# A change to a kernel

A Trainium2 kernel in Tile. Each change is traced through the code before it is run; then its result is given, and at the end why.

## The inputs

From the reference program:

~~~python
D_MODEL = 1024
BATCH = 1
SEQ = 1024
DEPTH = 2
DEC_BATCH = 8
DEC_SEQ = 4
PAST_LEN = 8192
PAGE_SIZE = 128
HEAD_DIM = 64
N_HEADS = D_MODEL // HEAD_DIM
N_GLA = (5 * N_HEADS) // 16
N_RET = (5 * N_HEADS) // 16
N_RWKV = N_HEADS - N_GLA - N_RET
MIX_WIDTH = N_HEADS * HEAD_DIM
RWKV_W = N_RWKV * HEAD_DIM
GLA_DK = HEAD_DIM // 2
GLA_K = N_GLA * GLA_DK
GLA_V = N_GLA * HEAD_DIM
RET_W = N_RET * HEAD_DIM
LORA_W = max(32, int(round(1.8 * D_MODEL ** 0.5 / 32)) * 32)
LORA_A = max(32, int(round(1.8 * D_MODEL ** 0.5 / 32)) * 32)
LORA_G = max(32, int(round(0.6 * D_MODEL ** 0.8 / 32)) * 32)
GLA_LORA = 16
GLA_GATE_NORM = 16.0
CHUNK = 64
D_FF = ((8 * D_MODEL // 3 + 127) // 128) * 128
CONV_W = 3
ALPHA = (2 * DEPTH) ** 0.25
BETA = (8 * DEPTH) ** -0.25
RWKV_GN_EPS = 64e-5
LN_EPS = 1e-5
RMS_EPS = 1e-6
ROPE_BASE = 10000.0
RWKV_SIZES = (RWKV_W, RWKV_W, RWKV_W, LORA_W, LORA_A, LORA_G)
RWKV_COLS = sum(RWKV_SIZES)
GLA_COLS = sum(GLA_SIZES)
~~~

The reference program's inputs, by name, type and shape:

~~~text
x_prompt: float32 [1, 1024, 1024]
x_sample: float32 [8, 4, 1024]
state_rwkv: float32 [2, 8, 6, 64, 64]
state_shift: float32 [2, 8, 1440]
state_gla: float32 [2, 8, 5, 32, 64]
state_ret: float32 [2, 8, 5, 64, 64]
state_conv: float32 [2, 8, 2, 5632]
w_in: float32 [2, 1024, 3696]
rwkv_mu: float32 [2, 1440]
rwkv_w0: float32 [2, 384]
rwkv_bw: float32 [2, 64, 384]
rwkv_a0: float32 [2, 384]
rwkv_ba: float32 [2, 64, 384]
rwkv_bg: float32 [2, 160, 384]
rwkv_kk: float32 [2, 384]
rwkv_ka: float32 [2, 384]
rwkv_rk: float32 [2, 6, 64]
rwkv_lnw: float32 [2, 384]
rwkv_lnb: float32 [2, 384]
gla_bgk: float32 [2, 16, 160]
gla_bgk_b: float32 [2, 160]
gla_norm_w: float32 [2, 64]
w_out: float32 [2, 1024, 1024]
ln1_g: float32 [2, 1024]
ln1_b: float32 [2, 1024]
ln2_g: float32 [2, 1024]
ln2_b: float32 [2, 1024]
ffn_up: float32 [2, 1024, 5632]
ffn_conv_w: float32 [2, 3, 5632]
ffn_conv_b: float32 [2, 5632]
ffn_down: float32 [2, 2816, 1024]
~~~

## The kernel

This version passes the check below. Parts that the changes do not touch are left out, as marked.

~~~python
import math
from contextlib import ExitStack
import numpy as np
import concourse.bass as bass
import concourse.tile as tile
from concourse import mybir
from concourse._compat import with_exitstack
F32 = mybir.dt.float32
F32R = mybir.dt.float32r
AF = mybir.ActivationFunctionType
ALU = mybir.AluOpType
PSUM = bass.MemoryType.PSUM
DRAM = bass.MemoryType.DRAM
P = 128
DEPTH = 2
D = 1024
KD = D // P
SEQ = 1024
NSEQ = 8
NSTEP = 4
NS = NSEQ * NSTEP
T = SEQ + NS
PAST = 8192
D_FF = 2816
NJ = D_FF // P
ALPHA = (2 * DEPTH) ** 0.25
NPAIR = 3
NA = 3 + 3 * NPAIR
GW = 320
EXPM05 = math.exp(-0.5)
NB = ((0, 384), (384, 384), (768, 288))
TT = [(t // 3, (t % 3) * P, P) for t in range(6)] + [(2, NS, P), (2, NS + P, P), (2, 0, NS)]
TS = 8
PP_MU, PP_W0, PP_A0, PP_KK, PP_KA, PP_RK = 0, 12, 15, 18, 21, 24
PP_LN = 27
PP_CV = 59
NPP = PP_CV + 4 * 2 * NJ
PB_LNW, PB_LNB, PB_GNW, PB_BGK = 0, 384, 768, 832
NPB = 992
# ... lines 40 to 48 stand in the diff
@with_exitstack
def step_kernel(ctx: ExitStack, tc: tile.TileContext, xT, wA, wB, wO, wU, wD, pp, pb, lora, bg, bgk, shT, cvT, srw, sgl, srt,
                cst, rot, yT, o_rwp, o_shp, o_glp, o_rtp, o_cvp, o_rws, o_gls, o_rts, depth=DEPTH):
    nc = tc.nc
    V, A, G, TE = nc.vector, nc.scalar, nc.gpsimd, nc.tensor
    def pool(name, bufs=1, space=None, stack=ctx):
        kw = {} if space is None else {"space": space}
        return stack.enter_context(tc.tile_pool(name=name, bufs=bufs, reuse_waits="tile", **kw))
# ... lines 57 to 59 left out
    dp = pool("dp", 1, DRAM)
# ... lines 61 to 63 left out
    def C(name, rows=P, r0=0):
        o, w = CS[name]
        return cs[r0:r0 + rows, o:o + w]
    ident = C("id")
    def eps(i, rows=P):
        o = CS["eps"][0] + i
        return cs[:rows, o:o + 1]
# ... lines 71 to 73 left out
    def weight(ap, shape, name):
        n = int(np.prod(shape))
        raw = wp.tile([P, 1024], F32, tag="wr", name=name + "r", bufs=2)
        h = wp.tile([P, 1024], F32R, tag="wh", name=name + "h", bufs=3)
        lo = wp.tile([P, 1024], F32R, tag="wl", name=name + "l", bufs=3)
        nc.sync.dma_start(raw[:, :n].rearrange("p (a b) -> p a b", a=shape[0]), ap)
        split(h[:, :n], lo[:, :n], raw[:, :n])
        return (h[:, :n].rearrange("p (a b) -> p a b", a=shape[0]), lo[:, :n].rearrange("p (a b) -> p a b", a=shape[0]))
    def mm3(ps, lh, ll, rh, rl, first, last):
        TE.matmul(ps, lh, rh, start=first, stop=False)
        TE.matmul(ps, lh, rl, start=False, stop=False)
        TE.matmul(ps, ll, rh, start=False, stop=last)
# ... lines 86 to 89 left out
    def gemm_ch(w, xs, n, name):
        ps = pg.tile([P, 512], F32, tag="g", name=name)[:, :NB[n][1]]
        wh, wl = w
        xh, xl = xs[n]
        for k in range(KD):
            mm3(ps, wh[:, k], wl[:, k], xh[k], xl[k], k == 0, k == KD - 1)
        return ps
    resid = [None] * 3
    ydram = dp.tile([9, P, D], F32, name="ydram")
    xdram = dp.tile([KD, P, T], F32, name="xdram")
    xs = []
    with tc.tile_pool(name="x0", bufs=3, reuse_waits="tile") as x0:
# ... lines 102 to 108 left out
    for l in range(depth):
# ... lines 110 to 114 left out
        def pc(i, rows=P, r0=0):
            return ppt[r0:r0 + rows, i:i + 1]
        mstk = ExitStack()
        mp = mstk.enter_context(tc.tile_pool(name=f"mp{l}", bufs=1, reuse_waits="tile"))
        pm = mstk.enter_context(tc.tile_pool(name=f"pm{l}", bufs=4, space=PSUM, reuse_waits="tile"))
        rstk = ExitStack()
        rp = rstk.enter_context(tc.tile_pool(name=f"rp{l}", bufs=1, reuse_waits="tile"))
        def pmt(name):
            return pm.tile([P, 512], F32, tag="m", name=name)
        pbt = mp.tile([P, NPB], F32, name="pbt")
# ... lines 125 to 127 left out
        bgt = mp.tile([P, 2, 384], F32, name="bgt")
# ... lines 129 to 134 left out
        nsh = mp.tile([P, NA, 9], F32, name="nsh")
# ... lines 136 to 140 left out
        def dvc(i, rows=P, r0=0):
            return dv[r0:r0 + rows, i:i + 1]
        def evac_p(ps, n, m, prev, tag, bufs):
            if n < 2:
                p = rp.tile([P, 385], F32, tag=tag, name=f"p{m}_{n}", bufs=bufs)
                if n == 0:
                    G.memset(p[:, 0:1], 0.0)
                else:
                    A.copy(p[:, 0:1], prev[:, 384:385])
                A.copy(p[:, 1:385], ps)
            else:
                p = rp.tile([P, 385], F32, tag=tag, name=f"p{m}_{n}", bufs=bufs)
                s = p[:, 0:40].rearrange("p (b t) -> p b t", b=8)
                G.tensor_copy(s[:, :, 0], sht[:, m])
                A.copy(p[:, 40:41], prev[:, 384:385])
                A.copy(s[:, :, 1:5], ps[:, 0:NS].rearrange("p (b t) -> p b t", b=8))
                A.copy(p[:, 41:297], ps[:, NS:288])
                G.tensor_copy(nsh[:, m, 0:1], p[:, 296:297])
                G.tensor_copy(nsh[:, m, 1:9], s[:, :, 4])
            return p
        def regions(p, n):
            if n < 2:
                return [(p[:, 1:385], p[:, 0:384], 0, 384)]
            s = p[:, 0:40].rearrange("p (b t) -> p b t", b=8)
# ... lines 165 to 171 stand in the diff
                A.activation(tv, prev[:rows], AF.Copy, scale=pc(PP_MU + m, rows))
                o = dst(a, b)
                cu = cur[:rows]
                if len(o.shape) == 3 and len(cu.shape) == 2:
                    cu = cu.rearrange("p (c t) -> p c t", t=o.shape[2])
                    tv = tv.rearrange("p (c t) -> p c t", t=o.shape[2])
                elif len(cu.shape) == 3 and len(o.shape) == 2:
                    o = o.rearrange("p (b t) -> p b t", b=8)
                V.scalar_tensor_tensor(o, cu, dvc(m, rows), tv, ALU.mult, ALU.add)
        twx, sg0, sg1, gkT = [], [], [], []
        for m in range(3):
            w = weight(wA[l, m], (KD, P), f"wA{m}")
            prev = None
# ... lines 185 to 191 stand in the diff
                mix(p, n, m, lambda a, b: t[:rows, a:b], rows)
                if m == 0:
                    A.activation(t[0:64], t[0:64], AF.Tanh)
                    twx.append(t)
                else:
                    A.activation(t[:rows], t[:rows], AF.Tanh, scale=0.5)
                    V.tensor_scalar(t[:rows], t[:rows], 0.5, 0.5, ALU.mult, ALU.add)
                    (sg0 if m == 1 else sg1).append(t)
                if m == 2:
                    A.copy(t[32:48], ps[32:48])
                    gkT.append(t)
# ... lines 203 to 237 stand in the diff
            za = pmt("za")
            TE.matmul(za[:, :W], lorat[64:128, js], twx[n][64:128], start=True, stop=True)
            lw = tmp("lw")[:, :W]
            A.activation(lw, zw[:, :W], AF.Tanh, bias=dvc(12 + j), scale=0.5)
            ta = tmp("ta")[:, :W]
            A.activation(ta, za[:, :W], AF.Tanh, bias=dvc(15 + j), scale=0.5)
            V.tensor_scalar(lw, lw, -0.5 * EXPM05, -0.5 * EXPM05, ALU.mult, ALU.add)
            L = tmp("L")[:, :W]
            V.tensor_tensor_scan(L, C("scan") if n < 2 else C("scan2"), lw, 0.0, ALU.mult, ALU.add)
            pi = tmp("pi")[:, :W]
            A.activation(pi, L, AF.Exp, scale=-1.0)
            for q in parts:
                G.memset(q["p"][:, :, 0:1], 1.0)
                A.activation(q["p"][:, :, 1:], dn(L, q), AF.Exp)
            sq = tmp("sq", "lw")[:, :W]
            A.activation(sq, k[:, :W], AF.Square, scale=pc(PP_KK + j))
            ss = pmt("ss")
# ... lines 255 to 463 stand in the diff
        def group_units(gi):
            us = []
            for a, b in ((0, 3), (3, 6), (6, 8)):
                us.append((a, b) + weight(wB[l, gi, :, a:b], (b - a, GW), f"wB{gi}_{a}"))
            return us
        def gemm_tok(us, tt):
            n, o, rows = TT[tt]
            ps = pg.tile([P, 512], F32, tag="g", name="gt")
            xh, xl = xs[n]
            for a, b, wh, wl in us:
                for k in range(a, b):
                    mm3(ps[:, 0:GW], xh[k][:, o:o + P], xl[k][:, o:o + P], wh[:, k - a], wl[:, k - a], k == 0, k == KD - 1)
            return ps[:rows, 0:GW]
        def hv(x):
            return x.rearrange("p (h v) -> p h v", v=64)
        def finish(op, tt, rows, nw, dst):
            w = op.shape[1]
            nh = w // 64
            sq = gp_.tile([P, GW], F32, tag="rsq", name="rsq", bufs=2)[:rows, :w]
# ... lines 483 to 490 stand in the diff
        def gate(us, ob, col):
            for tt, (n, o, rows) in enumerate(TT):
                ps = gemm_tok(us, tt)
                th = gp_.tile([P, GW], F32, tag="th", name="th", bufs=2)[:rows]
                A.activation(th, ps, AF.Tanh, scale=0.5)
                V.scalar_tensor_tensor(th, th, 1.0, ps, ALU.add, ALU.mult)
                y = gp_.tile([P, GW], F32, tag="yg", name="yg", bufs=2)[:rows]
                V.scalar_tensor_tensor(y, th, 0.5, ob[tt], ALU.mult, ALU.mult)
                nc.sync.dma_start(ydram[tt, :rows, col:col + GW], y)
        lg = gp_.tile([P, 9, 160], F32, name="lg")
        for tt, (n, o, rows) in enumerate(TT):
            z = pmt(f"z{tt}")
            TE.matmul(z[:rows, 0:160], gkT[n][32:48, o:o + rows], bgkt[32:48], start=True, stop=True)
            V.tensor_tensor(lg[:rows, tt], z[:rows, 0:160], pbt[:rows, PB_BGK:PB_BGK + 160], ALU.add)
        le = gp_.tile([P, 3, 160], F32, tag="le", name="le")
        for a, b, rows in ((0, 3, P), (3, 6, P), (6, 8, P), (8, 9, NS)):
# ... lines 507 to 526 left out
        for tt in [TS] + list(range(8)):
            n, o, rows = TT[tt]
            smp = tt == TS
            ps = gemm_tok(us, tt)
            bp = pmt("bp")
# ... lines 532 to 546 left out
            tp = pmt("gtp")
# ... lines 548 to 560 left out
            at = gp_.tile([P, 5, P], F32, tag="at", name="at", bufs=2)[:rows, :, :rows]
            mk = C("smask" if smp else "glamask", rows)
            for g0, g1 in ((0, 4), (4, 5)):
                sp = pmt("gsp")
# ... lines 565 to 574 left out
            if smp:
# ... lines 576 to 579 left out
                for h in range(5):
                    hs, iq, g = hq(h)
# ... lines 582 to 586 left out
                for i, (g0, g1, pr_) in enumerate(((0, 4, P), (4, 5, 32))):
                    up = pmt("gup")
# ... lines 589 to 625 left out
        for pi in range(2):
# ... lines 627 to 630 left out
            for tt in [TS] + list(range(8)):
# ... lines 632 to 664 left out
                at = gp_.tile([P, 5, P], F32, tag="at", name="at", bufs=2)[:rows, :nh, :rows]
                mk = C("smask" if smp else "retmask", rows)
                sp = pmt("rsp")
# ... lines 668 to 676 left out
                gs = sorted({h // 2 for h in heads})
                if smp:
# ... lines 679 to 683 left out
                    for i, h in enumerate(heads):
                        hs, iq, _, g = hx(h)
# ... lines 686 to 690 left out
                    for g in gs:
                        g_ = P if g < 2 else 64
                        up = pmt("rup")
# ... lines 694 to 704 left out
                else:
                    for i, h in enumerate(heads):
                        hs, iq, _, g = hx(h)
                        TE.matmul(op[:, i * 64:(i + 1) * 64], qT[hs, iq], sr[hs, g], start=False, stop=i == nh - 1)
                    up = pmt("rup")
                    for h in heads:
                        _, _, hs, g = hx(h)
# ... lines 712 to 726 left out
        fp = fstk.enter_context(tc.tile_pool(name=f"fp{l}", bufs=1, reuse_waits="tile"))
        pf = fstk.enter_context(tc.tile_pool(name=f"pf{l}", bufs=4, space=PSUM, reuse_waits="tile"))
        ysx = [xtiles("y", n) for n in range(3)]
        for tt in (0, 1, 2, 3, 4, 5, TS, 6, 7):
# ... lines 731 to 733 left out
            for g in range(2):
                tp = pf.tile([P, 512], F32, tag="d", name="ytp")[:, 0:4 * rows].rearrange("p (k t) -> p k t", k=4)
# ... lines 736 to 741 left out
        def layer_norm(n, acc, gcol, out_split, name):
            o, W = NB[n]
            s1 = fp.tile([P, 384], F32, tag="s1", name="s1", bufs=2)[:, :W]
            s2 = fp.tile([P, 384], F32, tag="s2", name="s2", bufs=2)[:, :W]
            for k in range(KD):
                if k == 0:
                    A.activation(s2, acc[0], AF.Square)
                    continue
                sq = fp.tile([P, 384], F32, tag="sq", name="sq", bufs=2)[:, :W]
                A.activation(sq, acc[k], AF.Square)
                G.tensor_tensor(s1, acc[0] if k == 1 else s1, acc[k], ALU.add)
                G.tensor_tensor(s2, s2, sq, ALU.add)
            mp1 = pf.tile([P, 512], F32, tag="d", name="lnm")[:, :W]
            mp2 = pf.tile([P, 512], F32, tag="d", name="lnv")[:, :W]
            TE.matmul(mp1, C("ones"), s1, start=True, stop=True)
            TE.matmul(mp2, C("ones"), s2, start=True, stop=True)
# ... lines 758 to 765 stand in the diff
                V.tensor_tensor(acc[k], acc[k], s2, ALU.mult)
                V.tensor_scalar(acc[k], acc[k], pc(gcol + k), pc(gcol + 8 + k), ALU.mult, ALU.add)
                if out_split:
                    split(hl[0][k], hl[1][k], acc[k])
            return hl
        lneps = fp.tile([P, 1], F32, tag="lneps", name="lneps")
        G.memset(lneps, 1e-5)
        acc = [[fp.tile([P, w], F32, tag=f"acc{n}", name=f"acc{n}", bufs=8) for _ in range(KD)] for n, (o, w) in enumerate(NB)]
        xsrc = xT if l == 0 else xdram
        for m in range(KD):
            w = weight(wO[l, m], (KD, P), f"wO{m}")
            for n, (o, W) in enumerate(NB):
                xr = fp.tile([P, 384], F32, tag="xr", name="xr", bufs=2)[:, :W]
                nc.scalar.dma_start(xr, xsrc[m, :, o:o + W])
                ps = gemm_ch(w, ysx, n, f"po{m}")
# ... lines 781 to 786 left out
        for g0 in range(0, NJ, GRP):
            hs_, wd_ = [], []
            for j in range(g0, min(g0 + GRP, NJ)):
                hj = []
                ws = [weight(wU[l, j + i * NJ], (KD, P), f"wU{j}_{i}") for i in range(2)]
                prev = [None, None]
                for n, (o, W) in enumerate(NB):
                    cc = []
# ... lines 795 to 846 left out
        xs = []
        for n, (o, W) in enumerate(NB):
# ... lines 849 to 880 left out
def _consts():
    c = np.zeros((P, NCS), np.float64)
    def put(name, a):
        o, w = CS[name]
        a = np.asarray(a, np.float64).reshape(a.shape[0], -1)
        assert a.shape[1] == w, (name, a.shape)
        c[:a.shape[0], o:o + w] = a
    i = np.arange(P)
    put("id", np.eye(P))
    put("ones", np.full((P, P), 1.0 / D))
    put("bones", (i[:, None] // 64 == i[None] // 64) * 1.0)
    s, t = np.arange(64)[:, None], np.arange(64)[None]
    put("rkmask", np.tile(np.concatenate([s <= t, s < t], 1), (2, 1)) * 1.0)
# ... lines 894 to 911 stand in the diff
    put("retmask", (i[:, None] <= i[None]) * 1.0)
    put("smask", blk & (s <= t))
    put("tri", gm / 16.0)
    put("tri_s", (blk & (s <= t)) / 16.0)
    put("ind2", (i[:, None] // 64 == np.arange(2)[None]) / 16.0)
    put("ind8", sq.T / 16.0)
# ... lines 918 to 924 stand in the diff
    put("gend4", ge ** NSTEP)
    return c.astype(np.float32)
def _rotary():
    frac = np.arange(32, dtype=np.float32) * np.float32(1.0 / 31.0)
    inv = np.float32(1.0) / (10000.0 ** frac.astype(np.float64)).astype(np.float32)
    gam = 1.0 - 2.0 ** (-5.0 - np.arange(5))
    out = np.zeros((9, 2, P, 2, 5, 32), np.float64)
    slots = (((0, 0), (0, 1), (1, 0), (1, 1), (0, 4)), ((0, 2), (0, 3), (1, 2), (1, 3), (1, 4)))
    for tt in range(9):
        rows = TT[tt][2]
        if tt == TS:
            step = np.arange(rows) % 4
# ... lines 937 to 947 left out
def host_inputs(inp):
    f = {k: np.asarray(v) for k, v in inp.items()}
    L = DEPTH
# ... lines 951 to 954 left out
    d["wA"] = tiles(_pad_cols(f["w_in"], _A_COLS), NA)
# ... lines 956 to 979 left out
def host_outputs(o):
    L = DEPTH
# ... lines 982 to 994 left out
    return tuple(np.ascontiguousarray(a) for a in out)
# ... lines 996 to 1009 left out
~~~

## The check

Each version is built for the chip and then run in the instruction-level simulator with its race detector on. The run must end, and the outputs must be finite and agree with the reference within bounds. A version can fail by a data race, a semaphore race, a deadlock, NaN or inf, wrong values, a read of memory that it has not written, or a refusal by the build. The simulator fills memory that was never written with NaN and refuses most reads of bytes that still belong to an earlier tile. Tile gives a tile its slot at its first write; tiles of one tag take their slots in the order in which the code first writes them, while other ready work may be reordered; a deadlock over slots is found when the kernel is built.

## Change 1, to the kernel above

~~~diff
--- before.py
+++ after.py
@@ -40,9 +40,9 @@
 CS = {}
 _off = 0
 for _n, _w in (("id", 128), ("ones", 128), ("bones", 128), ("rkmask", 128), ("rkmask_s", 64),
-               ("low", 6 * 64), ("low_s", 2 * 32), ("up1", 64), ("up1_s", 32), ("seq", 8 * 32), ("seqh", 2 * 8 * 32), ("m4", 4), ("row8", 8),
+               ("seq", 8 * 32), ("m4", 4), ("row8", 8),
                ("glamask", 128), ("retmask", 128), ("smask", 32), ("tri", 128), ("tri_s", 32),
-               ("ind2", 2), ("ind8", 8), ("h2", 2), ("scan", 384), ("scan2", 288), ("eps", 4), ("gend", 3), ("gend4", 3)):
+               ("ind2", 2), ("ind8", 8), ("h2", 2), ("scan", 384), ("scan2", 288), ("eps", 5), ("gend", 3), ("gend4", 3)):
     CS[_n] = (_off, _w)
     _off += _w
 NCS = _off
@@ -165,7 +165,7 @@
             return [(s[:, :, 1:5], s[:, :, 0:4], 0, NS), (p[:, 41:297], p[:, 40:296], NS, 288)]
         def mix(p, n, m, dst, rows=P):
             for cur, prev, a, b in regions(p, n):
-                t = rp.tile([P, 384], F32, tag="mixt", name="mixt", bufs=2)
+                t = rp.tile([P, 384], F32, tag="pi", name="mixt", bufs=1)
                 tv = t[:rows, 0:b - a]
                 if len(cur.shape) == 3:
                     tv = tv.rearrange("p (b t) -> p b t", b=8)
@@ -185,7 +185,7 @@
             for n in range(3):
                 nw = NB[n][1]
                 ps = gemm_ch(w, xs, n, f"pa{m}_{n}")
-                p = evac_p(ps, n, m, prev, "pr", 9)
+                p = evac_p(ps, n, m, prev, "pr", 6)
                 prev = p
                 rows = P if m < 2 else 32
                 t = mp.tile([P, nw], F32, tag=f"sh{m}_{n}", name=f"sh{m}_{n}")
@@ -203,35 +203,32 @@
         def rwkv_prep(j, n, pr, pk, pv):
             W = NB[n][1]
             def tmp(name, tag=None, shape=None, bufs=2):
-                bufs = 1 if name in ("lw", "ta", "L", "pi", "kp", "sq", "rn") else bufs
+                bufs = 1 if name in ("lw", "ta", "L", "pi", "kf", "rk", "sq", "rn", "r", "k", "v", "bk") else bufs
                 return rp.tile(shape or [P, 384], F32, tag=tag or name, name=name, bufs=bufs)
             nch = 6 if n < 2 else 4
-            arv = tmp("arv", "arv", [P, 1152])[:, :nch * 192 + (0 if n < 2 else 128)]
-            bk = tmp("bk", "bk", [P, 768])[:, :nch * 128 + (0 if n < 2 else 128)]
+            ra = tmp("ra", "ra", [P, 768])[:, :nch * P + (0 if n < 2 else 64)]
+            v = tmp("v")[:, :W]
+            bk = tmp("bk", "bk", [P, 768])[:, :nch * 128 + (0 if n < 2 else 64)]
             pt = tmp("pt", "pt", [P, 390])[:, :nch * 65 + (0 if n < 2 else 40)]
             parts = []
             if n == 2:
                 parts.append(dict(d=slice(0, NS), g=8, t=4,
                                   p=pt[:, 0:40].rearrange("p (c t) -> p c t", c=8),
-                                  arv=[arv[:, i * 32:(i + 1) * 32].rearrange("p (c t) -> p c t", c=8) for i in range(3)],
+                                  ra=[ra[:, i * 32:(i + 1) * 32].rearrange("p (c t) -> p c t", c=8) for i in range(2)],
                                   bk=[bk[:, i * 32:(i + 1) * 32].rearrange("p (c t) -> p c t", c=8) for i in range(2)]))
-            a0, b0, p0, d0 = (0, 0, 0, 0) if n < 2 else (128, 128, 40, NS)
-            av = arv[:, a0:].rearrange("p (c i t) -> p c i t", c=nch, i=3)
+            a0, b0, p0, d0 = (0, 0, 0, 0) if n < 2 else (64, 64, 40, NS)
+            av = ra[:, a0:].rearrange("p (c i t) -> p c i t", c=nch, i=2)
             bv = bk[:, b0:].rearrange("p (c i t) -> p c i t", c=nch, i=2)
             parts.append(dict(d=slice(d0, d0 + nch * 64), g=nch, t=64,
                               p=pt[:, p0:].rearrange("p (c t) -> p c t", c=nch),
-                              arv=[av[:, :, i] for i in range(3)], bk=[bv[:, :, i] for i in range(2)]))
+                              ra=[av[:, :, i] for i in range(2)], bk=[bv[:, :, i] for i in range(2)]))
             def dn(x, q):
                 return x[:, q["d"]].rearrange("p (c t) -> p c t", c=q["g"])
             r = tmp("r")
             k = tmp("k")
             mix(pr, n, 3 + 3 * j, lambda a, b: r[:, a:b])
             mix(pk, n, 4 + 3 * j, lambda a, b: k[:, a:b])
-            def vdst(a, b):
-                if n < 2:
-                    return parts[0]["arv"][2]
-                return arv[:, 64:96] if a == 0 else parts[1]["arv"][2]
-            mix(pv, n, 5 + 3 * j, vdst)
+            mix(pv, n, 5 + 3 * j, lambda a, b: v[:, a:b])
             js = slice(j * P, (j + 1) * P)
             zw = pmt("zw")
             TE.matmul(zw[:, :W], lorat[0:64, js], twx[n][0:64], start=True, stop=True)
@@ -255,209 +252,251 @@
             TE.matmul(ss[:, :W], C("bones"), sq, start=True, stop=True)
             rn = tmp("rn", "L")[:, :W]
             V.tensor_scalar(rn, ss[:, :W], 1e-24, None, ALU.max)
-            A.activation(rn, rn, AF.Sqrt)
-            V.reciprocal(rn, rn)
+            A.activation(rn, rn, AF.Ln, scale=65536.0)
+            A.activation(rn, rn, AF.Exp, scale=-0.5, bias=eps(4))
             kkn = rn
-            V.tensor_tensor(kkn, k[:, :W], rn, ALU.mult)
-            V.tensor_scalar(kkn, kkn, pc(PP_KK + j), None, ALU.mult)
-            kp = tmp("kp")[:, :W]
-            V.tensor_scalar(kp, ta, dvc(18 + j), dvc(21 + j), ALU.mult, ALU.add)
-            G.tensor_tensor(kp, kp, k[:, :W], ALU.mult)
-            rk = tmp("rk")[:, :W]
+            V.scalar_tensor_tensor(kkn, k[:, :W], pc(PP_KK + j), rn, ALU.mult, ALU.mult)
+            kf = tmp("kf", "lw")[:, :W]
+            V.tensor_scalar(kf, ta, dvc(18 + j), dvc(21 + j), ALU.mult, ALU.add)
+            kp = k[:, :W]
+            G.tensor_tensor(kp, kf, kp, ALU.mult)
+            rk = tmp("rk", "lw")[:, :W]
             G.tensor_tensor(rk, r[:, :W], kp, ALU.mult)
+            bp = pmt("bp")
+            tts = [(n * 3 + i, i) for i in range(3 if n < 2 else 2)] + ([(TS, 2)] if n == 2 else [])
+            for tt, i in tts:
+                _, o, rows = TT[tt]
+                TE.matmul(bp[:rows, i * 2:i * 2 + 2], rk[:, o:o + rows], rkc[j], start=True, stop=True)
+            bn = rp.tile([P, 6], F32, tag="bn", name="bn", bufs=3)
+            if n < 2:
+                A.copy(bn, bp[:, 0:6])
+            else:
+                A.copy(bn[:, 0:4], bp[:, 0:4])
+                A.copy(bn[:NS, 4:6], bp[:NS, 4:6])
             V.scalar_tensor_tensor(ta, ta, 1.0, kkn, ALU.add, ALU.mult)
             for q in parts:
-                V.scalar_tensor_tensor(q["arv"][1], dn(kkn, q), -1.0, q["p"][:, :, 0:q["t"]], ALU.mult, ALU.mult)
+                V.scalar_tensor_tensor(q["ra"][1], dn(kkn, q), -1.0, q["p"][:, :, 0:q["t"]], ALU.mult, ALU.mult)
                 V.scalar_tensor_tensor(q["bk"][0], dn(ta, q), 0.5, dn(pi, q), ALU.mult, ALU.mult)
                 V.tensor_tensor(q["bk"][1], dn(kp, q), dn(pi, q), ALU.mult)
-                G.tensor_tensor(q["arv"][0], dn(r, q), q["p"][:, :, 1:], ALU.mult)
-            return arv, bk, pt, rk
-        def rwkv_chunk(j, arc, bkc, Cn, ctag, apply_state):
+                G.tensor_tensor(q["ra"][0], dn(r, q), q["p"][:, :, 1:], ALU.mult)
+            return ra, v, bk, pt, bn
+        def rwkv_g(j, n, ra, v, bk):
+            nch = 6 if n < 2 else 4
+            e0, e1 = (0, 0) if n < 2 else (64, P)
+            gm = rp.tile([P, 1536], F32, tag="gm", name="gm", bufs=2)[:, :nch * 256 + e1]
+            bkt = rp.tile([P, 768], F32, tag="bkt", name="bkt", bufs=2)[:, :nch * P + e1]
+            sav = rp.tile([P, 768], F32, tag="sav", name="sav", bufs=2)[:, :nch * P + e1]
+            vt = rp.tile([P, 3, P], F32, tag="vt", name="vt", bufs=2)
+            if n == 2:
+                for h in range(2):
+                    hs = slice(h * 64, h * 64 + 64)
+                    gps = pmt("gps")
+                    TE.matmul(gps[:64, :64], bk[hs, 0:64], ra[hs, 0:64], start=True, stop=True)
+                    V.tensor_tensor(gm[:64, h * 64:(h + 1) * 64], gps[:64, :64], C("rkmask_s", 64), ALU.mult)
+                tp = pmt("tp")
+                TE.matmul(tp[:64, 0:P], bk[:, 0:64], ident, start=True, stop=True)
+                TE.matmul(tp[:NS, P:2 * P], v[:, 0:NS], ident, start=True, stop=True)
+                A.copy(bkt[:64, 0:P], tp[:64, 0:P])
+                A.copy(sav[NS:64, 0:P], tp[0:NS, P:2 * P])
+                A.copy(vt[:NS, 2], tp[0:NS, P:2 * P])
+            g4 = gm[:, e1:].rearrange("p (c h t) -> p c h t", c=nch, h=2)
+            for c0 in range(0, nch, 4):
+                c1 = min(c0 + 4, nch)
+                w = (c1 - c0) * P
+                for h in range(2):
+                    hs = slice(h * 64, h * 64 + 64)
+                    gps = pmt("gps")
+                    for c in range(c0, c1):
+                        cc = slice(e0 + c * P, e0 + (c + 1) * P)
+                        TE.matmul(gps[:, (c - c0) * P:(c - c0 + 1) * P], bk[hs, cc], ra[hs, cc], start=True, stop=True)
+                    V.tensor_tensor(g4[:, c0:c1, h], gps[:, 0:w].rearrange("p (c t) -> p c t", t=P),
+                                    C("rkmask").unsqueeze(1).to_broadcast([P, c1 - c0, P]), ALU.mult)
+                tb = pmt("tb")
+                for c in range(c0, c1):
+                    TE.transpose(tb[:, (c - c0) * P:(c - c0 + 1) * P], bk[:, e0 + c * P:e0 + (c + 1) * P], ident)
+                A.copy(bkt[:, e1 + c0 * P:e1 + c0 * P + w], tb[:, :w])
+            nt = nch // 2
+            tv = pmt("tv")
+            for i in range(nt):
+                o = (NS if n == 2 else 0) + i * P
+                TE.transpose(tv[:, i * P:(i + 1) * P], v[:, o:o + P], ident)
+            A.copy(vt[:, 0:nt], tv[:, 0:nt * P].rearrange("p (i v) -> p i v", v=P))
+            sv = sav[64:P, e1:].rearrange("p (i c v) -> p i c v", c=2, v=P)
+            for i in range(2):
+                A.copy(sv[:, :, i], tv[i * 64:i * 64 + 64, 0:nt * P].rearrange("p (i v) -> p i v", v=P))
+            return gm, bkt, sav, vt
+        def rwkv_solve(j, n, gm, eng):
+            nch = 6 if n < 2 else 4
+            e0 = 0 if n < 2 else P
+            q = 2 * nch
+            ns = 2 * q + (2 if n == 2 else 0)
+            g3 = gm[:, e0:].rearrange("p (c t) -> p c t", t=P)
+            gd = dp.tile([64, 12, 64], F32, tag="gd", name="gd", bufs=2)
+            nc.sync.dma_start(gd[:, :q], g3[0:64, :, 64:P])
+            S = rp.tile([26, 32, 32], F32, tag="S", name="S", bufs=1)[:ns]
+            for d in range(2):
+                nc.sync.dma_start(S[d * q:(d + 1) * q], gd[d * 32:(d + 1) * 32, :q, d * 32:(d + 1) * 32].rearrange("s q t -> q s t"))
+            if n == 2:
+                gs = dp.tile([NS, 2, NS], F32, tag="gs", name="gs", bufs=2)
+                gsv = gm[0:NS, 0:P].rearrange("p (h i t) -> p h i t", h=2, i=2)[:, :, 1]
+                nc.sync.dma_start(gs, gsv)
+                nc.sync.dma_start(S[2 * q:], gs.rearrange("s q t -> q s t"))
+            for i in range(1, 31):
+                tm = rp.tile([26, 256], F32, tag="tm", name="tm", bufs=1)[:ns, :i * (31 - i)].rearrange("p (a b) -> p a b", a=i)
+                eng.tensor_tensor(tm, S[:, 0:i, i:i + 1].to_broadcast([ns, i, 31 - i]),
+                                  S[:, i:i + 1, i + 1:32].to_broadcast([ns, i, 31 - i]), ALU.mult)
+                eng.tensor_tensor(S[:, 0:i, i + 1:32], S[:, 0:i, i + 1:32], tm, ALU.add)
+            Sf = S.rearrange("p s t -> p (s t)")
+            eng.memset(Sf[:, 0:1024:33], 1.0)
+            ud = dp.tile([26, 32, 32], F32, tag="ud", name="ud", bufs=2)[:ns]
+            nc.sync.dma_start(ud, S)
+            for d in range(2):
+                nc.sync.dma_start(g3[d * 32:(d + 1) * 32, :, 64 + d * 32:96 + d * 32], ud[d * q:(d + 1) * q].rearrange("q s t -> s q t"))
+            if n == 2:
+                nc.sync.dma_start(gsv, ud[2 * q:].rearrange("q s t -> s q t"))
+            xps = pmt("xps")
+            for i in range(q):
+                TE.matmul(xps[0:32, i * 32:(i + 1) * 32], g3[0:32, i, 64:96], ident[0:32, 0:32], start=True, stop=True)
+            x11 = rp.tile([32, 12, 32], F32, tag="x11", name="x11", bufs=1)[:, :q]
+            A.copy(x11.rearrange("p q s -> p (q s)"), xps[0:32, :q * 32])
+            tps = pmt("tps")
+            for i in range(q):
+                TE.matmul(tps[32:64, i * 32:(i + 1) * 32], g3[0:32, i, 96:P], x11[:, i], start=True, stop=True)
+            T2 = rp.tile([64, 384], F32, tag="T2", name="T2", bufs=1)
+            A.copy(T2[32:64, :q * 32], tps[32:64, :q * 32])
+            ups = pmt("ups")
+            for i in range(q):
+                TE.matmul(ups[0:32, i * 32:(i + 1) * 32], T2[32:64, i * 32:(i + 1) * 32], g3[32:64, i, 96:P], start=True, stop=True)
+            A.copy(g3[0:32, :, 96:P], ups[0:32, :q * 32].rearrange("p (c t) -> p c t", t=32))
+        def rwkv_core(Cn, gmc, savc, z, y, update):
             C2 = 2 * Cn
-            smp = Cn == NS
-            gm = rp.tile([P, 2, P], F32, tag="gm", name="gm", bufs=3)[:C2, :, :C2]
+            zp = pmt("zp")
+            z(zp)
             for h in range(2):
-                hs = slice(h * 64, h * 64 + 64)
-                gps = pmt("gps")
-                TE.matmul(gps[:C2, :C2], bkc[hs, 0:C2], arc[hs, 0:C2], start=True, stop=True)
-                V.tensor_tensor(gm[:, h], gps[:C2, :C2], C("rkmask_s" if smp else "rkmask", C2), ALU.mult)
-            tp = pmt("tp")
-            if smp:
-                TE.matmul(tp[:C2, 0:P], bkc[:, 0:C2], ident, start=True, stop=True)
-                TE.matmul(tp[:C2, P:2 * P], arc[:, Cn:Cn + C2], ident, start=True, stop=True)
-            else:
-                TE.transpose(tp[:, 0:P], bkc[:, 0:C2], ident)
-                TE.transpose(tp[:, P:2 * P], arc[:, Cn:Cn + C2], ident)
-            bkt = rp.tile([P, P], F32, tag="bkt", name="bkt", bufs=3)[:C2]
-            A.copy(bkt, tp[:C2, 0:P])
-            sav = rp.tile([P, P], F32, tag="sav", name="sav", bufs=3)[:C2]
-            A.copy(sav[Cn:C2], tp[Cn:C2, P:2 * P])
-            xu = rp.tile([64, 2, 2, 64], F32, tag="xu", name="xu", bufs=3)[:Cn, :, :, :Cn]
-            nup = gm[0:Cn, :, Cn:C2]
-            ap = pmt("ap")[:Cn, 0:2 * Cn].rearrange("p (h t) -> p h t", h=2)
-            for h in range(2):
-                TE.matmul(ap[:, h], nup[:, h], ident[:Cn, :Cn], start=True, stop=True)
-            def low(i):
-                return C("low_s" if smp else "low", Cn)[:, i * Cn:(i + 1) * Cn].unsqueeze(1).to_broadcast([Cn, 2, Cn])
-            up1 = C("up1_s" if smp else "up1", Cn).unsqueeze(1).to_broadcast([Cn, 2, Cn])
-            V.tensor_tensor(xu[:, :, 0], ap, low(0), ALU.mult)
-            G.tensor_tensor(xu[:, :, 1], nup, up1, ALU.mult)
-            xuf = xu.rearrange("p h i t -> p (h i) t")
-            V.tensor_tensor(xuf, xuf, ident[:Cn, :Cn].unsqueeze(1).to_broadcast([Cn, 4, Cn]), ALU.add)
-            nl = 2 if smp else 6
-            for i in range(1, nl):
-                t1 = pmt("t1")[:Cn, 0:2 * Cn].rearrange("p (h t) -> p h t", h=2)
-                for h in range(2):
-                    TE.matmul(t1[:, h], nup[:, h], xu[:, h, 0], start=True, stop=True)
-                tm = rp.tile([64, 2, 64], F32, tag="tm", name="tm", bufs=3)[:Cn, :, :Cn]
-                V.tensor_tensor(tm, t1, low(i), ALU.mult)
-                u1 = pmt("u1")[:Cn, 0:4 * Cn].rearrange("p (h i t) -> p h i t", h=2, i=2)
-                for h in range(2):
-                    if i < nl - 1:
-                        TE.matmul(u1[:, h, 0], xu[:, h, 1], tm[:, h], start=True, stop=True)
-                    TE.matmul(u1[:, h, 1], tm[:, h], xu[:, h, 1], start=True, stop=True)
-                if i < nl - 1:
-                    V.tensor_tensor(xu, xu, u1, ALU.add)
-                else:
-                    V.tensor_tensor(xu[:, :, 1], xu[:, :, 1], u1[:, :, 1], ALU.add)
-            zp = pmt("zp")
-            apply_state.z(zp)
-            for h in range(2):
-                TE.matmul(zp[:Cn, h * 64:(h + 1) * 64], gm[Cn:C2, h, Cn:C2], sav[Cn:C2, h * 64:(h + 1) * 64], start=False, stop=h == 1)
-            zs = rp.tile([64, P], F32, tag="zs", name="zs", bufs=3)[:Cn]
+                TE.matmul(zp[:Cn, h * 64:(h + 1) * 64], gmc[Cn:C2, h, Cn:C2], savc[Cn:C2, h * 64:(h + 1) * 64], start=False, stop=h == 1)
+            zs = rp.tile([64, P], F32, tag="zs", name="zs", bufs=2)[:Cn]
             A.copy(zs, zp[:Cn, 0:P])
             sp = pmt("sp")
             for h in range(2):
-                TE.matmul(sp[:Cn, h * 64:(h + 1) * 64], xu[:, h, 1], zs[:, h * 64:(h + 1) * 64], start=True, stop=True)
-            V.tensor_copy(sav[0:Cn], sp[:Cn, 0:P])
+                TE.matmul(sp[:Cn, h * 64:(h + 1) * 64], gmc[0:Cn, h, Cn:C2], zs[:, h * 64:(h + 1) * 64], start=True, stop=True)
+            V.tensor_copy(savc[0:Cn], sp[:Cn, 0:P])
+            update()
             yp = pmt("yp")
-            apply_state.y(yp)
+            y(yp)
             for h in range(2):
-                TE.matmul(yp[:Cn, h * 64:(h + 1) * 64], gm[:, h, 0:Cn], sav[:, h * 64:(h + 1) * 64], start=False, stop=h == 1)
-            apply_state.update(bkt, sav)
-            return yp, tp
-        class Prompt:
-            def __init__(s, arc, st, pcol, new):
-                s.arc, s.st, s.pcol, s.new = arc, st, pcol, new
-            def _mm(s, out, i):
-                TE.matmul(out[:64, 0:P], s.arc[:, i * 64:(i + 1) * 64], s.st, start=True, stop=False)
-            def z(s, out):
-                s._mm(out, 1)
-            def y(s, out):
-                s._mm(out, 0)
-            def update(s, bkt, sav):
+                TE.matmul(yp[:Cn, h * 64:(h + 1) * 64], gmc[0:C2, h, 0:Cn], savc[0:C2, h * 64:(h + 1) * 64], start=False, stop=h == 1)
+            return yp
+        def prompt_chunk(arc, gmc, bktc, savc, st, new, pcol, ysd):
+            so = rp.tile([P, P], F32, tag="so", name="so", bufs=2)
+            A.activation(so, st, AF.Copy, scale=pcol)
+            def update():
                 up = pmt("up")
                 for h in range(2):
                     hs = slice(h * 64, h * 64 + 64)
-                    TE.matmul(up[hs, 0:64], bkt[:, hs], sav[:, hs], start=True, stop=True)
-                so = rp.tile([P, P], F32, tag="so", name="so", bufs=2)
-                A.activation(so, s.st, AF.Copy, scale=s.pcol)
+                    TE.matmul(up[hs, 0:64], bktc[:, hs], savc[:, hs], start=True, stop=True)
                 for h in range(2):
                     hs = slice(h * 64, h * 64 + 64)
-                    V.scalar_tensor_tensor(s.new[hs, hs], up[hs, 0:64], s.pcol[hs], so[hs, hs], ALU.mult, ALU.add)
-        class Sample:
-            def __init__(s, arc, ss, pend):
-                s.arc, s.ss, s.pend = arc, ss, pend
-            def _mm(s, out, i):
-                am = rp.tile([P, 2, 8, NS], F32, tag="am", name="am", bufs=1)
+                    V.scalar_tensor_tensor(new[hs, hs], up[hs, 0:64], pcol[hs], so[hs, hs], ALU.mult, ALU.add)
+            yp = rwkv_core(64, gmc, savc, lambda o: TE.matmul(o[:64, 0:P], arc[:, 64:P], st, start=True, stop=False),
+                           lambda o: TE.matmul(o[:64, 0:P], arc[:, 0:64], st, start=True, stop=False), update)
+            A.copy(ysd, yp[:64, 0:P])
+        def sample_chunk(arc, gmc, bktc, savc, ss, pend, ysd):
+            def state(i):
+                def run(out):
+                    am = rp.tile([P, 2, 8, NS], F32, tag="S", name="am", bufs=1)
+                    for h in range(2):
+                        V.scalar_tensor_tensor(am[:, h], arc[:, i * NS:(i + 1) * NS].unsqueeze(1).to_broadcast([P, 8, NS]), C("h2")[:, h:h + 1],
+                                               C("seq").rearrange("p (b t) -> p b t", b=8), ALU.mult, ALU.mult)
+                    for h in range(2):
+                        for b in range(8):
+                            TE.matmul(out[:NS, h * 64:(h + 1) * 64], am[:, h, b], ss[:, b], start=h == 0 and b == 0, stop=False)
+                return run
+            yp = rwkv_core(NS, gmc, savc, state(1), state(0), lambda: None)
+            A.copy(ysd, yp[:NS, 0:P])
+            up = pmt("ups")
+            for h in range(2):
+                hs = slice(h * 64, h * 64 + 64)
+                sx = rp.tile([64, 8, 64], F32, tag="S", name="sx", bufs=1)
+                V.tensor_tensor(sx, savc[:, hs].unsqueeze(1).to_broadcast([64, 8, 64]),
+                                C("row8", 64).unsqueeze(2).to_broadcast([64, 8, 64]), ALU.mult)
+                TE.matmul(up[hs, :], bktc[:, hs], sx.rearrange("p b v -> p (b v)"), start=True, stop=True)
+            u3 = up.rearrange("p (b v) -> p b v", b=8)
+            V.tensor_tensor(ss, ss, u3, ALU.add)
+            V.tensor_tensor(ss, ss, pend.to_broadcast([P, 8, 64]), ALU.mult)
+        def rwkv_out(j, tts, ys, vt, bn):
+            n, _, rows = TT[tts[0][0]]
+            i0, i1 = tts[0][1], tts[-1][1] + 1
+            ni = i1 - i0
+            js = slice(j * P, (j + 1) * P)
+            ysv, vtv = ys[:rows, i0:i1], vt[:rows, i0:i1]
+            mv = rp.tile([P, 3, 2, 2], F32, tag="gmv", name="gmv", bufs=2)[:rows, :ni]
+            gp = pmt("gp")
+            for i, (tt, _) in enumerate(tts):
+                o = TT[tt][1]
                 for h in range(2):
-                    V.tensor_tensor(am[:, h], s.arc[:, i * NS:(i + 1) * NS].unsqueeze(1).to_broadcast([P, 8, NS]),
-                                    C("seqh").rearrange("p (h b t) -> p h b t", h=2, b=8)[:, h], ALU.mult)
-                for h in range(2):
-                    for b in range(8):
-                        TE.matmul(out[:NS, h * 64:(h + 1) * 64], am[:, h, b], s.ss[:, b], start=h == 0 and b == 0, stop=False)
-            def z(s, out):
-                s._mm(out, 1)
-            def y(s, out):
-                s._mm(out, 0)
-            def update(s, bkt, sav):
-                up = pmt("ups")
+                    st = rp.tile([P, 6], F32, tag="gst", name="gst", bufs=2)[:rows]
+                    V.bn_stats(st, ysv[:, i, h * 64:(h + 1) * 64])
+                    V.bn_aggr(mv[:, i, h], st)
+                TE.matmul(gp[:rows, i * P:(i + 1) * P], sg0[n][:, o:o + rows], bgt[:, 0, js], start=i == 0, stop=False)
+                TE.matmul(gp[:rows, i * P:(i + 1) * P], sg1[n][0:32, o:o + rows], bgt[0:32, 1, js], start=False, stop=i == ni - 1)
+            rs = rp.tile([P, 3, 2], F32, tag="grs", name="grs", bufs=2)[:rows, :ni]
+            A.activation(rs, mv[:, :, :, 1], AF.Ln, bias=eps(0, rows))
+            A.activation(rs, rs, AF.Exp, scale=-0.5)
+            y = rp.tile([P, 3, P], F32, tag="yo", name="yo", bufs=1)[:rows, :ni]
+            bv = rp.tile([P, 3, P], F32, tag="bv", name="bv", bufs=1)[:rows, :ni]
+            G.tensor_tensor(bv.rearrange("p i (h v) -> p (i h) v", h=2), vtv.rearrange("p i (h v) -> p (i h) v", h=2),
+                            bn[:rows, 2 * i0:2 * i1].unsqueeze(2).to_broadcast([rows, 2 * ni, 64]), ALU.mult)
+            for i in range(ni):
                 for h in range(2):
                     hs = slice(h * 64, h * 64 + 64)
-                    sx = rp.tile([64, 8, 64], F32, tag="sx", name="sx", bufs=1)
-                    V.tensor_tensor(sx, sav[:, hs].unsqueeze(1).to_broadcast([64, 8, 64]),
-                                    C("row8", 64).unsqueeze(2).to_broadcast([64, 8, 64]), ALU.mult)
-                    TE.matmul(up[hs, :], bkt[:, hs], sx.rearrange("p b v -> p (b v)"), start=True, stop=True)
-                u3 = up.rearrange("p (b v) -> p b v", b=8)
-                V.tensor_tensor(s.ss, s.ss, u3, ALU.add)
-                V.tensor_tensor(s.ss, s.ss, s.pend.to_broadcast([P, 8, 64]), ALU.mult)
-        def rwkv_out(j, tt, ys, vt, rk):
-            n, o, rows = TT[tt]
-            js = slice(j * P, (j + 1) * P)
-            st = rp.tile([P, 2, 6], F32, tag="gst", name="gst", bufs=2)[:rows]
-            mv = rp.tile([P, 2, 2], F32, tag="gmv", name="gmv", bufs=2)[:rows]
-            for h in range(2):
-                V.bn_stats(st[:, h], ys[:rows, h * 64:(h + 1) * 64])
-                V.bn_aggr(mv[:, h], st[:, h])
-            rs = rp.tile([P, 2], F32, tag="grs", name="grs", bufs=2)[:rows]
-            A.activation(rs, mv[:, :, 1], AF.Sqrt, bias=eps(0, rows))
-            V.reciprocal(rs, rs)
-            gp = pmt("gp")
-            TE.matmul(gp[:rows, 0:P], sg0[n][:, o:o + rows], bgt[:, 0, js], start=True, stop=False)
-            TE.matmul(gp[:rows, 0:P], sg1[n][0:32, o:o + rows], bgt[0:32, 1, js], start=False, stop=True)
-            rkc = rp.tile([P, 2], F32, tag="rkc", name="rkc", bufs=2)
-            V.tensor_scalar(rkc, C("h2"), pc(PP_RK + j), None, ALU.mult)
-            TE.matmul(gp[:rows, P:P + 2], rk[:, o:o + rows], rkc, start=True, stop=True)
-            bn = rp.tile([P, 2], F32, tag="bn", name="bn", bufs=2)[:rows]
-            V.tensor_copy(bn, gp[:rows, P:P + 2])
-            y = rp.tile([P, P], F32, tag="yo", name="yo", bufs=2)[:rows]
-            for h in range(2):
-                hs = slice(h * 64, h * 64 + 64)
-                V.tensor_scalar(y[:, hs], ys[:rows, hs], mv[:, h, 0:1], rs[:, h:h + 1], ALU.subtract, ALU.mult)
-            G.tensor_tensor(y, y, pbt[:rows, PB_LNW + j * P:PB_LNW + (j + 1) * P], ALU.mult)
-            G.tensor_tensor(y, y, pbt[:rows, PB_LNB + j * P:PB_LNB + (j + 1) * P], ALU.add)
-            for h in range(2):
-                hs = slice(h * 64, h * 64 + 64)
-                V.scalar_tensor_tensor(y[:, hs], vt[:rows, hs], bn[:, h:h + 1], y[:, hs], ALU.mult, ALU.add)
-            V.tensor_tensor(y, y, gp[:rows, 0:P], ALU.mult)
-            nc.sync.dma_start(ydram[tt, :rows, js], y)
+                    V.tensor_scalar(y[:, i, hs], ysv[:, i, hs], mv[:, i, h, 0:1], rs[:, i, h:h + 1], ALU.subtract, ALU.mult)
+            G.tensor_tensor(bv, bv, pbt[:rows, PB_LNB + j * P:PB_LNB + (j + 1) * P].unsqueeze(1).to_broadcast([rows, ni, P]), ALU.add)
+            G.tensor_tensor(y, y, pbt[:rows, PB_LNW + j * P:PB_LNW + (j + 1) * P].unsqueeze(1).to_broadcast([rows, ni, P]), ALU.mult)
+            V.tensor_tensor(y, y, bv, ALU.add)
+            V.tensor_tensor(y, y, gp[:rows, 0:ni * P].rearrange("p (i v) -> p i v", i=ni), ALU.mult)
+            for i, (tt, _) in enumerate(tts):
+                nc.sync.dma_start(ydram[tt, :rows, js], y[:, i])
+        rkc = []
         for j in range(NPAIR):
-            pt_ = [[], [], []]
-            for i in range(3):
-                m = 3 + 3 * j + i
-                w = weight(wA[l, m], (KD, P), f"wA{m}")
-                prev = None
-                for n in range(3):
-                    ps = gemm_ch(w, xs, n, f"pa{m}_{n}")
-                    prev = evac_p(ps, n, m, prev, "pr", 9)
-                    pt_[i].append(prev)
+            t = rp.tile([P, 2], F32, tag=f"rkc{j}", name="rkc")
+            V.tensor_scalar(t, C("h2"), pc(PP_RK + j), None, ALU.mult)
+            rkc.append(t)
+        for j in range(NPAIR):
+            ws = [weight(wA[l, 3 + 3 * j + i], (KD, P), f"wA{3 + 3 * j + i}") for i in range(3)]
             ss = rp.tile([P, 8, 64], F32, tag="ss", name="ss", bufs=1)
             nc.scalar.dma_start(ss, srw[l, j])
             sts = [rp.tile([P, P], F32, tag="st", name="st", bufs=2) for _ in range(2)]
             for t in sts:
                 G.memset(t, 0.0)
-            st = sts[0]
+            cur = 0
+            prev = [None] * 3
             for n in range(3):
-                arv, bk, pt, rk = rwkv_prep(j, n, pt_[0][n], pt_[1][n], pt_[2][n])
+                for i in range(3):
+                    m = 3 + 3 * j + i
+                    ps = gemm_ch(ws[i], xs, n, f"pa{m}_{n}")
+                    prev[i] = evac_p(ps, n, m, prev[i], "pr", 6)
+                ra, v, bk, pt, bn = rwkv_prep(j, n, *prev)
+                gm, bkt, sav, vt = rwkv_g(j, n, ra, v, bk)
+                rwkv_solve(j, n, gm, G if n == 1 else V)
+                ys = rp.tile([P, 3, P], F32, tag="ys", name="ys", bufs=1)
+                e0, e1 = 0, 0
                 if n == 2:
-                    ys = rp.tile([P, P], F32, tag="ys", name="ys", bufs=2)
-                    vt = rp.tile([P, P], F32, tag="vt", name="vt", bufs=2)
+                    e0, e1 = 64, P
                     pend = pt[:, 0:40].rearrange("p (b t) -> p b t", b=8)[:, :, 4:5]
-                    yp, tp = rwkv_chunk(j, arv[:, 0:96], bk[:, 0:64], NS, "s", Sample(arv, ss, pend))
-                    A.copy(ys[:NS], yp[:NS, 0:P])
-                    A.copy(vt[:NS], tp[NS:2 * NS, P:2 * P])
-                    rwkv_out(j, TS, ys, vt, rk)
+                    sample_chunk(ra[:, 0:64], gm[:64, 0:P].rearrange("p (h t) -> p h t", h=2), bkt[:64, 0:P], sav[:64, 0:P], ss, pend, ys[:NS, 2])
+                    rwkv_out(j, [(TS, 2)], ys, vt, bn)
                     nc.sync.dma_start(o_rws[l, j], ss)
-                nch = 6 if n < 2 else 4
-                a0, b0, p0 = (0, 0, 0) if n < 2 else (128, 128, 40)
-                for c in range(nch):
-                    if c % 2 == 0:
-                        ys = rp.tile([P, P], F32, tag="ys", name="ys", bufs=2)
-                        vt = rp.tile([P, P], F32, tag="vt", name="vt", bufs=2)
-                    arc = arv[:, a0 + c * 192:a0 + (c + 1) * 192]
-                    bkc = bk[:, b0 + c * 128:b0 + (c + 1) * 128]
-                    new = sts[1] if st is sts[0] else sts[0]
-                    yp, tp = rwkv_chunk(j, arc, bkc, 64, "p", Prompt(arc, st, pt[:, p0 + c * 65 + 64:p0 + c * 65 + 65], new))
-                    st = new
+                p0 = 0 if n < 2 else 40
+                for c in range(6 if n < 2 else 4):
                     hr = slice((c % 2) * 64, (c % 2) * 64 + 64)
-                    A.copy(ys[hr], yp[:64, 0:P])
-                    A.copy(vt[hr], tp[64:128, P:2 * P])
-                    if c % 2 == 1:
-                        rwkv_out(j, n * 3 + c // 2, ys, vt, rk)
+                    prompt_chunk(ra[:, e0 + c * P:e0 + (c + 1) * P], gm[:, e1 + c * 256:e1 + (c + 1) * 256].rearrange("p (h t) -> p h t", h=2),
+                                 bkt[:, e1 + c * P:e1 + (c + 1) * P], sav[:, e1 + c * P:e1 + (c + 1) * P], sts[cur], sts[1 - cur],
+                                 pt[:, p0 + c * 65 + 64:p0 + c * 65 + 65], ys[hr, c // 2])
+                    cur = 1 - cur
+                rwkv_out(j, [(n * 3 + i, i) for i in range(3 if n < 2 else 2)], ys, vt, bn)
             for h in range(2):
                 hs = slice(h * 64, h * 64 + 64)
-                nc.sync.dma_start(o_rwp[l, j, hs], st[hs, hs])
-        nc.sync.dma_start(o_shp[l], nsh)
+                nc.sync.dma_start(o_rwp[l, j, hs], sts[cur][hs, hs])
         rstk.close()
         gstk = ExitStack()
         gp_ = gstk.enter_context(tc.tile_pool(name=f"gp{l}", bufs=1, reuse_waits="tile"))
@@ -483,8 +522,8 @@
             A.activation(sq, op, AF.Square)
             sm = gp_.tile([P, 5], F32, tag="rsm", name="rsm", bufs=2)[:rows, :nh]
             V.tensor_reduce(sm, hv(sq), mybir.AxisListType.X, ALU.add)
-            A.activation(sm, sm, AF.Sqrt, bias=eps(1, rows), scale=1.0 / 64)
-            V.reciprocal(sm, sm)
+            A.activation(sm, sm, AF.Ln, bias=eps(1, rows), scale=1.0 / 64)
+            A.activation(sm, sm, AF.Exp, scale=-0.5)
             V.tensor_tensor(hv(dst), hv(op), sm.unsqueeze(2).to_broadcast([rows, nh, 64]), ALU.mult)
             if nw:
                 G.tensor_tensor(hv(dst), hv(dst), pbt[:rows, PB_GNW:PB_GNW + 64].unsqueeze(1).to_broadcast([rows, 5, 64]), ALU.mult)
@@ -758,8 +797,8 @@
             A.copy(s1, mp1)
             A.activation(s2, mp1, AF.Square)
             V.tensor_tensor(s2, mp2, s2, ALU.subtract)
-            A.activation(s2, s2, AF.Sqrt, bias=lneps)
-            V.reciprocal(s2, s2)
+            A.activation(s2, s2, AF.Ln, bias=lneps)
+            A.activation(s2, s2, AF.Exp, scale=-0.5)
             hl = xtiles(name, n) if out_split else None
             for k in range(KD):
                 V.tensor_tensor(acc[k], acc[k], s1, ALU.subtract)
@@ -894,18 +933,9 @@
     s, t = np.arange(NS)[:, None], np.arange(NS)[None]
     blk = s // 4 == t // 4
     put("rkmask_s", np.tile(np.concatenate([blk & (s <= t), blk & (s < t)], 1), (2, 1)) * 1.0)
-    def low(n, lv):
-        t, s = np.arange(n)[:, None], np.arange(n)[None]
-        b = 1 << lv
-        return ((t // (2 * b) == s // (2 * b)) & (t // b % 2 == 1) & (s // b % 2 == 0)) * 1.0
-    put("low", np.concatenate([low(64, v) for v in range(6)], 1))
-    put("low_s", np.concatenate([low(NS, v) for v in range(2)], 1))
-    put("up1", low(64, 0).T)
-    put("up1_s", low(NS, 0).T)
     sq = (np.arange(8)[:, None] == np.arange(NS)[None] // 4) * 1.0
     put("seq", np.tile(sq.reshape(1, -1), (P, 1)))
     put("row8", np.tile(sq.T, (4, 1)))
-    put("seqh", ((i[:, None] // 64 == np.arange(2)[None])[:, :, None] * sq.reshape(1, 1, -1)))
     put("m4", (i[:, None] // 32 == np.arange(4)[None]) * 1.0)
     gm = (i[:, None] // 64 == i[None] // 64) & (i[:, None] <= i[None])
     put("glamask", gm * 1.0)
@@ -918,7 +948,7 @@
     put("h2", (i[:, None] // 64 == np.arange(2)[None]) * 1.0)
     put("scan", np.tile((np.arange(384) % 64 != 0) * 1.0, (P, 1)))
     put("scan2", np.tile(np.concatenate([np.arange(NS) % 4 != 0, np.arange(256) % 64 != 0]) * 1.0, (P, 1)))
-    put("eps", np.tile(np.array([[64e-5, 1e-6, math.log(32 ** -0.5), 1.0]]), (P, 1)))
+    put("eps", np.tile(np.array([[64e-5, 1e-6, math.log(32 ** -0.5), 1.0, 8 * math.log(2.0)]]), (P, 1)))
     gam = 1.0 - 2.0 ** (-5.0 - np.arange(5))
     ge = np.concatenate([np.repeat(gam, 64), np.ones(64)]).reshape(3, P).T
     put("gend", ge ** SEQ)
~~~

### Trace

1. Hunks in order.
- Constants: `low`, `low_s`, `up1`, `up1_s` and `seqh` go; `eps` widens to 5.
- `mix`: its scratch moves to tag "pi", one slot.
- `evac_p` call: "pr" goes from 9 to 6 slots.
- `rwkv_prep`: `arv` becomes `ra` plus `v`; several tags drop to one slot.
- Main hunk: Sqrt plus reciprocal becomes Ln plus Exp; bonus `bn` moves into prep; new `rwkv_g`, `rwkv_solve` (DRAM tiles gd, gs, ud), `rwkv_core`, batched `rwkv_out`, new pair loop; the end of that loop changes.
- `finish`, `layer_norm`: Ln/Exp. `_consts`: matching removals and a fifth eps value.

2. Constants. `eps(4)` reads column 4, filled by `8 * math.log(2.0)`. With `scale=65536.0`, exp(-0.5·(ln x + 16 ln 2) + 8 ln 2) = x^-0.5. The floor 1e-24 becomes 6.6e-20, a normal fp32 value. The printed users of the deleted names are all deleted with them.

3. Do the reduced slots make a cycle? For "pr", stage n holds three previous and three current tiles, six in all. At n=1 the three new tiles take the remaining slots; at n=2 they need the n=0 slots, whose readers are `prep(0)` and the column copies of n=1, both earlier in code. For "lw", the order is lw, sq, kf, rk: the scan reads lw before sq, the `ss` matmul reads sq before kf, and `G.tensor_tensor(kp, kf, kp, ...)` reads kf before rk. For "L", pi and the `q["p"]` Exps read L before rn is written. For "pi", each mix scratch is consumed by its own `scalar_tensor_tensor`, and pi itself is read before the next prep. Three weights live at once fit wh and wl with 3 slots, released by the n=2 GEMMs. No cycle appears.

4. Layout at n=2. `ra` is 4·128+64 = 576 of 768; sample r and a occupy 0:64, prompt starts at 64. `gm` is 1024+128 = 1152 of 1536. `bkt` and `sav` are 640 of 768. `v[:, o:o+P]` ends at 32+128+128 = 288 = W. For the sample, `sav[NS:64, 0:P]` is copied from PSUM and `V.tensor_copy(savc[0:Cn], ...)` writes rows 0:32 before y reads `savc[0:C2]`. Rows 64:128 of that sample block stay unwritten, but the passed slice is `sav[:64, 0:P]`. Prompt chunks get rows 64:128 through `sv` and rows 0:64 in the core. Every read is preceded by its writer.

5. Does the solve compute the inverse? For n<2, q=12 and ns=24; for n=2, q=8 and ns=18, within 26. At i=1, column 1 of row 0 times row 1 adds into row 0, columns 2:32. At i=15, tm holds 15·16 = 240 of 256 elements. At i=30 one column remains. Row i has not been changed when used, since only rows below i were updated, so X[s,t] = N[s,t] + ΣX[s,i]N[i,t] results. Diagonal step 33 ends at 1023. The block step gives x11 = X11ᵀ, tps = N12ᵀX11ᵀ, ups = X11·N12·X22, the right corner. Output at partitions 32:64 from row group 0 is a legal tile position.

6. Are the DRAM round trips ordered? `gd` is written, then read into S; `ud` is written from S, then read into g3. All are Tile tiles, so Tile orders them by tracked accesses. The Trainium skill's DMA page warns that the same queue does not order two DMAs; the tracked semaphore does. At n=1 the engine is GpSimd; the PSUM reads in this function stay on ScalarE, and S and tm are SBUF. Its rows remain on their own partitions. That closes.

7. PSUM groups. In `rwkv_out`, `start=i == 0` begins bank gp once, and later column blocks use start False. By the Trainium skill's PSUM page the first matmul clears the whole bank's bits over the written quadrants, so the i=1 sg0 matmul overwrites and its sg1 matmul adds. For bp every 2-column matmul is complete alone, and clearing bits leaves data intact. Four "m" slots cover zp, sp, up, yp, each consumed without needing a fifth.

8. Sample masks: `C("h2")[:, h:h + 1]` times `seq` reproduces the old seqh product. am, sx and S share one "S" slot; their largest size is 1024 floats, and the readers of each precede the next first write.

9. State and batch output. `so` reads st before update; new is the other tile of the pair, and its earlier readers are tracked. Sixteen chunks bring cur back to 0. `vt[:NS, 2]`, `ys[:NS, 2]` and `bn[:NS, 4:6]` are written before the TS output reads them. `mv[:, :, :, 1]` matches rs as [rows, ni, 2].

10. Who stores each output at the end of the loop? New: `nc.sync.dma_start(o_rwp[l, j, hs], sts[cur][hs, hs])` and `o_rws` inside n==2. The old text then had `nc.sync.dma_start(o_shp[l], nsh)`, marked with a minus. Is it added elsewhere? No plus line names `o_shp` or reads `nsh`. `evac_p` still fills `nsh[:, m, 0:1]` and `nsh[:, m, 1:9]` for all 12 m, the last at j=2, n=2, but nothing printed carries the tile to DRAM. Left-out lines are unchanged, and the old store came after the last evacuation, where the complete nsh first exists.

11. Consequence: for both layers `o_shp` receives no write. No instruction reads it, so no on-chip refusal arises and no wait depends on it. The run ends with that DRAM output still in its initial NaN fill, which the finiteness check meets. The other Ln/Exp edits have positive arguments because eps is added.

12. Weighing: the solver and slot reductions close under the printed lines; the total of all pools cannot be formed here. The lost shift-state store holds on every schedule. The forecast is a finished run with NaN in the shift-state output; wrong values would follow only if that output buffer began finite.

Verdict before the run: it produces NaN or inf (chance of passing: 4 in 100).

### Result

The version produced NaN or inf.

~~~text
output 0 (1, 1024, 1024): relative error 8.908e-06 (under 2e-2 is asked for); farthest at (0, 508, 208): 0.6616673469543457 for 0.6616179347038269
output 1 (8, 4, 1024): relative error 8.545e-06 (under 2e-2 is asked for); farthest at (0, 0, 947): -0.8780993819236755 for -0.8780199885368347
output 2 (2, 1, 6, 64, 64): relative error 7.567e-06 (under 2e-2 is asked for); farthest at (1, 0, 2, 4, 2): 4.02588415145874 for 4.025781154632568
output 3 (2, 1, 1440): relative error nan (under 2e-2 is asked for); farthest at (0, 0, 0): nan for 0.5658279657363892; 2880 of 2880 elements are not finite
output 4 (2, 1, 5, 32, 64): relative error 7.133e-06 (under 2e-2 is asked for); farthest at (0, 0, 1, 24, 61): 10.460123062133789 for 10.460296630859375
output 5 (2, 1, 5, 64, 64): relative error 4.150e-06 (under 2e-2 is asked for); farthest at (1, 0, 4, 1, 4): 2.0584285259246826 for 2.058377981185913
output 6 (2, 1, 2, 5632): relative error 7.003e-06 (under 2e-2 is asked for); farthest at (1, 0, 1, 711): 0.8183228969573975 for 0.818340003490448
output 7 (2, 8, 6, 64, 64): relative error 4.699e-06 (under 2e-2 is asked for); farthest at (1, 1, 2, 44, 31): 3.887225866317749 for 3.8872692584991455
output 8 (2, 8, 1440): relative error nan (under 2e-2 is asked for); farthest at (0, 0, 0): nan for -0.6729053854942322; 23040 of 23040 elements are not finite
output 9 (2, 8, 5, 32, 64): relative error 4.615e-06 (under 2e-2 is asked for); farthest at (1, 4, 3, 31, 31): -13.787402153015137 for -13.787511825561523
output 10 (2, 8, 5, 64, 64): relative error 2.458e-06 (under 2e-2 is asked for); farthest at (1, 7, 3, 41, 45): -0.917243480682373 for -0.9172539114952087
output 11 (2, 8, 2, 5632): relative error 6.173e-06 (under 2e-2 is asked for); farthest at (1, 7, 1, 2782): -0.31689512729644775 for -0.3168747127056122
~~~

## Trying a fix

Step 10 found it: the change drops `nc.sync.dma_start(o_shp[l], nsh)`. Outputs 3 and 8, the prompt and sample shift states of width 1440, are non-finite in all 2880 and 23040 elements, which fits one unwritten tensor holding both. The store must return after the pair loop, before `rstk.close()`.

~~~diff
--- before.py
+++ after.py
@@ -498,4 +498,5 @@
                 hs = slice(h * 64, h * 64 + 64)
                 nc.sync.dma_start(o_rwp[l, j, hs], sts[cur][hs, hs])
+        nc.sync.dma_start(o_shp[l], nsh)
         rstk.close()
         gstk = ExitStack()
~~~

The store stands after the last `evac_p` of j=2, n=2, so all 12 values of m are in `nsh`, and Tile makes the DMA wait for their writers. `nsh` lies in `mp`, which outlives `rstk`. No tile or slot is added. The other ten outputs were already within bounds, so a second hidden fault could only sit in the contents of `nsh`, whose copies the change leaves alone. Chance of passing: 97 in 100.

The patched version passed the check.

The run confirms that the missing store was the whole fault under this check; the patched version was not run on a chip. The patch cures the fault: it restores an output's only store and gives up no part of the change. The line could also stand after `rstk.close()`, since `nsh` comes from `mp`, whose stack that call does not close; the demand above that it return before that call was too strict.

## Why change 1 failed

The rule comes from the code: an output exists only if some instruction writes it, and filling an on-chip tile writes nothing to DRAM. Before the change, the one store behind the pair loop met this rule for each layer. A chip would be harmed too: whatever bytes lay in that buffer would be returned as shift state (not run).

The trace in hindsight. The forecast before the first run was right. Step 10 decided it by searching the added lines for the store's counterpart, and step 11 drew the right result, whole-output NaN.

The patched version's pass bears out the solver, the Ln/Exp forms and the slot reductions under this check, and the space that step 12 could not total was enough.

To carry over. When a change removes a DMA into an output, look among the added and the kept lines for an instruction that still writes the same part of that output; if there is none, that part stays unwritten, even where the tile is still filled on chip.
